# A change to a kernel

A Trainium2 kernel in Tile. Each change is traced through the code before it is run; then its result is given, and at the end why.

## The inputs

From the reference program:

~~~python
D_MODEL = 1024
BATCH = 1
SEQ = 256
DEPTH = 1
GRID_W = 64
CTX_LEN = 256
HEAD_DIM = 64
ATT_HEADS = 8
ATT_KV_HEADS = 2
ATT_GROUPS = ATT_HEADS // ATT_KV_HEADS
ATT_DIM = ATT_HEADS * HEAD_DIM
KV_DIM = ATT_KV_HEADS * HEAD_DIM
WINDOW = 128
BLOCK = 128
ROPE_BASE = 10000.0
ATT_SCALE = HEAD_DIM ** -0.5
NEG_INF = -1e30
RWKV_HEADS = 8
RWKV_DIM = RWKV_HEADS * HEAD_DIM
DECAY_LORA = 64
ICL_LORA = 64
GATE_LORA = 128
GN_EPS = 64e-5
N_EXPERTS = 32
TOP_K = 4
D_EXPERT = D_MODEL
SWIGLU_LIMIT = 7.0
SWIGLU_ALPHA = 1.702
MOE_BLOCK = 128
RMS_EPS = 1e-6
ATT_COLS = ATT_DIM + 2 * KV_DIM
RWKV_SIZES = (RWKV_DIM, RWKV_DIM, RWKV_DIM, DECAY_LORA, DECAY_LORA, ICL_LORA, ICL_LORA, GATE_LORA)
RWKV_COLS = sum(RWKV_SIZES)
RWKV_OFFSETS = tuple(int(o) for o in np.cumsum(RWKV_SIZES)[:-1])
GATE_COLS = 2 * D_MODEL
PROJ_COLS = ATT_COLS + RWKV_COLS + GATE_COLS
F32 = jnp.float32
kernel_name = 'hybrid_gqa_rwkv7_moe_diffusion_layer'
~~~

The reference program's inputs, by name, type and shape:

~~~text
x: float32 [1, 256, 1024]
c: float32 [1, 1024]
ctx: float32 [1, 256, 1024]
c_ctx: float32 [1024]
w_ada: float32 [1, 1024, 6144]
b_ada: float32 [1, 6144]
g_pre_mix: float32 [1, 1024]
g_post_mix: float32 [1, 1024]
g_pre_ffn: float32 [1, 1024]
g_post_ffn: float32 [1, 1024]
w_in: float32 [1, 1024, 4736]
b_in: float32 [1, 4736]
mu_prev: float32 [1, 1920]
mu_next: float32 [1, 1920]
att_sinks: float32 [1, 8]
w0_f: float32 [1, 512]
w0_b: float32 [1, 512]
w2_f: float32 [1, 64, 512]
w2_b: float32 [1, 64, 512]
a0_f: float32 [1, 512]
a0_b: float32 [1, 512]
a2_f: float32 [1, 64, 512]
a2_b: float32 [1, 64, 512]
g2: float32 [1, 128, 512]
k_k: float32 [1, 512]
k_a: float32 [1, 512]
r_k: float32 [1, 8, 64]
ln_x_w: float32 [1, 512]
ln_x_b: float32 [1, 512]
w_up_att: float32 [1, 512, 1024]
w_up_rwkv: float32 [1, 512, 1024]
w_out: float32 [1, 1024, 1024]
w_router: float32 [1, 1024, 32]
b_router: float32 [1, 32]
w_gate_up: float32 [1, 32, 1024, 2048]
b_gate_up: float32 [1, 32, 2048]
w_down: float32 [1, 32, 1024, 1024]
b_down: float32 [1, 32, 1024]
~~~

## The kernel

This version passes the check below. Parts that the changes do not touch are left out, as marked.

~~~python
import math
from contextlib import ExitStack
import concourse.bass as bass
import concourse.tile as tile
from concourse import mybir
from concourse._compat import with_exitstack
F32 = mybir.dt.float32
F32R = mybir.dt.float32r
I32 = mybir.dt.int32
AF = mybir.ActivationFunctionType
ALU = mybir.AluOpType
PSUM = bass.MemoryType.PSUM
AX = mybir.AxisListType
D = 1024
T = 256
NE = 32
HD = 64
ATT_SCALE = HD ** -0.5
GN_EPS = 64e-5
RMS_EPS = 1e-6
LIMIT = 7.0
ALPHA = 1.702
EH = math.exp(-0.5)
SLOT = 64
VAT = 12
K0, WL, AL, V0, KA, VA, R0, GL, Q0, G0 = 0, 4, 5, 6, 10, 11, 12, 16, 17, 21
NT_IN = 37
ENG = ("PE", "DVE", "Activation", "Pool")
FILL = dict(k0=2.91, k1=2.86, k=1.75, f0=5.3, f1=5.0, i0=0.7, j=0.5, j1=2.88, c1=2.0, c2=2.04, c3=2.4, d1=1.5, d2=2.58, c4=2.1, g=4.49)
_PC = {}
def _layout():
    o = 0
    for name, n in (("c", 16), ("bada", 16), ("gpre", 8), ("rb", 17), ("mup", 17), ("mun", 17),
                    ("qb", 4), ("kb", 2), ("w0", 8), ("a0", 8), ("kk", 4), ("ka", 4), ("rk", 4),
                    ("lnw", 4), ("lnb", 4), ("gb", 16)):
        _PC[name] = (o, n)
        o += n
    return o
NPC = _layout()
CO = {}
def _clayout():
    o = 0
    for name, n in (("bones", 128), ("cen", 128), ("rot", 128), ("cos", 256), ("sin", 256),
                    ("am0", 128), ("am1", 128), ("sm0", 128), ("sm1", 128), ("scan", 256), ("hb", 128)):
        CO[name] = (o, n)
        o += n
    o = 2048
    for name, n in (("ident", 128), ("one", 2), ("sel", 2), ("tri", 128)):
        CO[name] = (o, n)
        o += n
    return o
NCO = _clayout()
@with_exitstack
def kernel_body(ctx: ExitStack, tc: tile.TileContext, A, out, dbg=None, stop=None):
    nc = tc.nc
    PE, V, S, G = nc.tensor, nc.vector, nc.scalar, nc.gpsimd
    dma = nc.sync.dma_start
    def mm(o, lhsT, rhs, start=True, stop=True):
        PE.matmul(o, lhsT, rhs, start=start, stop=stop)
    def show(name, ap):
        if dbg is not None and name in dbg:
            dma(dbg[name], ap)
    psum = ctx.enter_context(tc.tile_pool(name="psum", bufs=1, space=PSUM))
    heap = ctx.enter_context(tc.tile_pool(name="heap", bufs=1))
    work = ctx.enter_context(tc.tile_pool(name="work", bufs=1))
    keep = ctx.enter_context(tc.tile_pool(name="keep", bufs=1))
    dram = ctx.enter_context(tc.tile_pool(name="dram", bufs=1, space=bass.MemoryType.DRAM))
    banks = {"pm": 4, "pf": 2, "pa": 2}
    works = {"wz": 4, "we": 5}
    def view(t, shape, p0=0):
        n = 1
        for d in shape[1:]:
            n *= d
        v = t[p0:p0 + shape[0], 0:n]
        if len(shape) == 3:
            v = v.rearrange("p (a b) -> p a b", b=shape[2])
        elif len(shape) == 4:
            v = v.rearrange("p (a b c) -> p a b c", b=shape[2], c=shape[3])
        return v
    def bank(tag, shape=(128, 512)):
        return view(psum.tile([128, 512], F32, tag=tag, name=tag, bufs=banks[tag]), shape)
    def U(slot, name, shape=(128, 2048)):
        return view(heap.tile([128, 2048], F32, tag="u" + slot, name=name), shape)
    def W(tag, name, shape):
        return view(work.tile([128, 520], F32, tag=tag, name=name, bufs=works[tag]), shape)
    def small(name, n, bufs=2):
        return work.tile([128, n], F32, tag=name, name=name, bufs=bufs)
    def split_hi(eng, hi, src):
        if eng is S:
            S.activation(hi.bitcast(F32R), src, AF.Copy)
        else:
            eng.tensor_copy(hi.bitcast(F32R), src)
    def split_lo(eng, lo, src, hi):
        eng.tensor_tensor(lo.bitcast(F32R), src, hi, op=ALU.subtract)
    def mm3(o, lhsT, rhs, start=True, stop=True):
        (ah, al_), (bh, bl) = ([t.bitcast(F32R) for t in q] for q in (lhsT, rhs))
        mm(o, ah, bl, start, False)
        mm(o, ah, bh, False, False)
        mm(o, al_, bh, False, stop)
    cst2 = keep.tile([128, 132], F32, name="cst2")
    pc = keep.tile([128, NPC], F32, name="pc")
    dma(pc, A["pcol"])
    dma(cst2, A["cst"][:, 2048:2180])
    xin = []
# ... lines 105 to 117 left out
    def C(name, a=0, b=None):
        o, n = CO[name]
        t = cst
        if o >= 2048:
            t, o = cst2, o - 2048
        return t[:, o + a:o + (n if b is None else b)]
    def P(name, i=0, n=None):
        o, m = _PC[name]
        return pc[:, o + i:o + i + (1 if n is None else n)]
    ident = C("ident")
    silu = keep.tile([128, 8, 2], F32, name="silu")
    cT = keep.tile([128, 8, 32], F32, name="cT")
# ... lines 130 to 132 left out
    V.tensor_scalar(silu, silu, 1.0, 0.5, op0=ALU.add, op1=ALU.mult)
    S.activation(small("ss", 2, 4)[:, 0:1], silu[:, 0, 0:1], AF.Sqrt)
    V.tensor_tensor(cT[:, :, 0:2], silu, cv, op=ALU.mult)
    def rms_scale(src, slot):
        junk = U(slot, "junk", (128, D))
        ss = small("ss", 2, 4)[:, 0:1]
        S.activation(junk, src, AF.Square, accum_out=ss)
        V.tensor_scalar(ss, ss, 1.0 / D, RMS_EPS, op0=ALU.mult, op1=ALU.add)
        S.activation(ss, ss, AF.Sqrt)
        V.reciprocal(ss, ss)
        return ss
    def mean_scale(ss):
        V.tensor_tensor(ss[:, 0:1], ss[:, 0:1], ss[:, 1:2], op=ALU.add)
        V.tensor_scalar(ss[:, 0:1], ss[:, 0:1], 1.0 / D, RMS_EPS, op0=ALU.mult, op1=ALU.add)
        S.activation(ss[:, 0:1], ss[:, 0:1], AF.Sqrt)
        V.reciprocal(ss[:, 0:1], ss[:, 0:1])
    hraw = [U(f"j{r}", "hraw", (128, 8, 256)) for r in range(2)]
    hT = [[U(f"h{2 * r + q}", f"h{r}{q}", (128, 8, 256)) for q in range(2)] for r in range(2)]
    region = ExitStack()
    region.enter_context(tc.manual_schedule(engines={mybir.EngineType.PE}))
    for i in range(4):
        rs = rms_scale(xin[i], "a5")
        V.tensor_scalar(xin[i], xin[i], rs, None, op0=ALU.mult)
# ... lines 156 to 158 left out
    def transposes(ks):
        for k in ks:
            tp = bank("pm", (128, 4, 128))
            for i in range(4):
                PE.transpose(tp[:, i, :], xin[i][:, k * 128:(k + 1) * 128], ident)
            tpv = tp.rearrange("p (r a) b -> p r (a b)", r=2)
            for r in (1, 0):
                if k % 2:
                    S.activation(hraw[r][:, k], tpv[:, r], AF.Copy)
                else:
                    V.tensor_copy(hraw[r][:, k], tpv[:, r])
    mod = keep.tile([128, 2, 8, 2], F32, name="mod")
    def modulation(q):
# ... lines 172 to 183 left out
        ba = P("bada", 0, 16).rearrange("p (j k) -> p j k", j=2)[:, :, ks]
        V.tensor_tensor(mod[:, :, ks], mtp, ba.unsqueeze(3).to_broadcast([128, 2, 2, 2]), op=ALU.add)
        gb = P("gpre", 2 * q, 2).unsqueeze(2).to_broadcast([128, 2, 2])
        V.scalar_tensor_tensor(mod[:, 1, ks], mod[:, 1, ks], 1.0, gb, op0=ALU.add, op1=ALU.mult)
        for k in range(2 * q, 2 * q + 2):
# ... lines 189 to 198 left out
    win = {}
    raws = [U(n, "raw", (128, 2, 1024)) for n in ("x0", "x1", "t0")]
    def prep(ti):
        if ti in win or ti >= NT_IN:
            return
        n = len(win)
        raw = raws[min(n // 2, 2)][:, n % 2]
        dma(raw, A["win"][ti])
        slot = ("w0", "w1", "a6", "a2", "q0", "a5", "x1")[n] if n < 7 else ("w0", "w1")[(n - 7) % 2]
        t = U(slot, "win", (128, 2, 1024))
        split_hi(S, t[:, 0], raw)
        split_lo((G, G, V, V, G, V)[n] if n < 6 else (G, V)[n % 2], t[:, 1], raw, t[:, 0])
        win[ti] = [t[:, q].rearrange("p (k c) -> p k c", c=128) for q in range(2)]
    def proj(ti, n, ps, ks):
        prep(ti)
        for k in ks:
            for r in range(n // 256):
                mm3(ps[:, r * 256:r * 256 + 256], [w[:, k] for w in win[ti]], [h[:, k] for h in hT[r]],
                    k == 0 and r == 0, k == 7 and r == n // 256 - 1)
        if 7 in ks:
            for t in range(ti + 1, ti + 4):
                if ti > 5:
                    prep(t)
    streams = []
    debt = [0.0]
    def fill(us):
        debt[0] = max(debt[0], 0.0) + us if debt[0] > 0 else debt[0] + us
        while debt[0] > 0 and streams:
            try:
                debt[0] -= next(streams[0])
            except StopIteration:
                streams.pop(0)
    def proj_g(ti, n, out, tag="pf"):
        ps = bank(tag, (128, n))
        step = 1024 // n
        for k in range(0, 8, step):
            proj(ti, n, ps, range(k, k + step))
            yield 1.35
        out.append(ps)
# ... lines 238 to 257 left out
    dpc = keep.tile([128, 66], F32, name="dpc")
# ... lines 259 to 269 left out
    hgb = keep.tile([128, 16], F32, name="hgb")
    V.tensor_scalar(hgb, P("gb", 0, 16), 0.5, None, op0=ALU.mult)
    sinks = keep.tile([128, 8], F32, name="sinks")
    dma(sinks, A["sinks"].partition_broadcast(128))
    def shifted_g(ti, n, dst):
        o = []
        yield from proj_g(ti, n, o)
        shifted(ti, n, dst, o[0])
    def shifted(ti, n, dst, ps):
        ns = n // 256
        zp = W("wz", "zp", (128, 2, 258))
        G.memset(zp[:, 0:ns, 0:258:257], 0.0)
        u = W("wz", "zu", (128, 512))
        psv = ps.rearrange("p (s t) -> p s t", t=256)
        uv = u[:, 0:n].rearrange("p (s t) -> p s t", t=256)
        S.activation(zp[:, 0:ns, 1:257], psv, AF.Identity, bias=P("rb", ti))
        S.activation(uv, psv, AF.Identity, bias=bc0[:, ti:ti + 1], scale=c0[:, ti:ti + 1])
        V.scalar_tensor_tensor(uv, zp[:, 0:ns, 0:256], P("mup", ti), uv, op0=ALU.mult, op1=ALU.add)
        V.scalar_tensor_tensor(dst.rearrange("p (s t) -> p s t", t=256), zp[:, 0:ns, 2:258], P("mun", ti), uv,
                               op0=ALU.mult, op1=ALU.add)
    dr_mod = dram.tile([4, 1024], F32, name="drmod")
    ada = {}
    def ada_tile(b, k, slot):
# ... lines 293 to 306 left out
        if k < 7:
            return
        mbg = [W("wz", "mbg", (128, 512)) for _ in range(2)]
        for i in range(2):
            dma(mbg[i], A["mrow"][b, i])
        ps = acc
# ... lines 313 to 316 left out
        V.tensor_tensor(mbg[0], ps, mbg[0], op=ALU.add)
        V.scalar_tensor_tensor(mbg[0], mbg[0], C("one", b, b + 1), mbg[1], op0=ALU.add, op1=ALU.mult)
        dma(dr_mod[2 * b:2 * b + 2].rearrange("a (h n) -> (a h) n", n=512), mbg[0][0:128:32])
    kf, nkk = U("a3", "kf", (128, 4, 512)), U("a4", "nkk", (128, 4, 512))
# ... lines 321 to 325 left out
    def ada_first():
        for k in range(8):
            yield from ada_tile(0, k, ("b0", "b1", "j0", "j1", "x0", "s1")[k % 6])
    def mix(a, b):
        todo = [a, b]
        while todo:
            for g in list(todo):
                try:
                    yield next(g)
                except StopIteration:
                    todo.remove(g)
    def chain_of(*gs):
        for g in gs:
            yield from g
# ... lines 340 to 345 left out
    ps = bank("pm")
    for j in range(4):
        sq = W("wz", "sq", (128, 512))
        S.activation(sq, kf[:, j], AF.Square, scale=P("kk", j))
        mm(ps[32 * j:32 * j + 32], C("bones", 0, 128)[:, 0:128:4], sq)
    fill(FILL["k1"])
    nrm = W("wz", "nrm", (128, 512))
    S.activation(nrm, ps, AF.Sqrt)
    S.activation(th, th, AF.Tanh)
    V.tensor_scalar(nrm, nrm, 1e-12, None, op0=ALU.max)
    nhi, nlo = (W("wz", n, (128, 512)) for n in ("nhi", "nlo"))
    hb = W("we", "hb", (128, 128))
    split_hi(G, hb, C("hb"))
# ... lines 359 to 364 left out
    for j in range(4):
        ps = bank("pm")
        js = slice(32 * j, 32 * j + 32)
        mm(ps, hb[js].bitcast(F32R), nlo[js].bitcast(F32R), True, False)
        mm(ps, hb[js].bitcast(F32R), nhi[js].bitcast(F32R), False, True)
        V.scalar_tensor_tensor(nkk[:, j], kf[:, j], nkkc[:, j:j + 1], ps, op0=ALU.mult, op1=ALU.mult)
    LCP = keep.tile([128, 4, 2, 8], F32, name="LCP")
    LCl = keep.tile([64, 2, 8, 8], F32, name="LCl")
# ... lines 373 to 375 left out
    dr_ch = dram.tile([2, 4, 128, 4, 448], F32, name="drch")
    dr_m = [dram.tile([2, 64, 8, 4, 64], F32, name=f"dm{s}") for s in range(2)]
    nfeat = [0]
    late = []
    def chunks(t):
        return t.rearrange("p (c t) -> p c t", t=64)
    def feat(s, j, d):
# ... lines 383 to 391 left out
        ps = bank("pm", (128, 2, 256))
# ... lines 393 to 401 left out
        E = W("we", "E", (128, 520))
# ... lines 403 to 431 left out
        for par in range(2):
# ... lines 433 to 435 left out
        ps = bank("pm", (128, 4, 128))
# ... lines 437 to 451 left out
        for par in range(2):
# ... lines 453 to 464 left out
        ps = bank("pm", (128, 256))
# ... lines 466 to 471 left out
    def rope(raw, dst):
        ps = bank("pf", (128, 256))
        mm(ps, C("rot"), raw)
        t = W("wz", "rt", (128, 256))
        V.tensor_tensor(t, ps, C("sin"), op=ALU.mult)
        G.tensor_tensor(dst, raw, C("cos"), op=ALU.mult)
        V.tensor_tensor(dst, dst, t, op=ALU.add)
# ... lines 479 to 489 left out
        ps = bank("pf", (128, 4, 128))
# ... lines 491 to 494 left out
    def att_queries():
        raw = []
        for j in range(5):
            if j < 4:
                o = []
                yield from proj_g(Q0 + j, 256, o)
                qraw = W("wz", "qraw", (128, 256))
                S.activation(qraw, o[0], AF.Identity, bias=qb8[:, j:j + 1], scale=ATT_SCALE)
                raw.append(qraw)
            if j > 0:
                rope(raw[j - 1], qT[:, j - 1, :])
                yield 0.4
    def last_state(s):
        a, b = (5 * s, 5 + 3 * s)
        for par in range(2):
            G.tensor_copy(LCl[:, :, par:8:2, a:b].rearrange("p d j c -> p j d c"),
                          LCP[par * 64:par * 64 + 64, :, :, a:b])
    def gate_low():
        yield from shifted_g(GL, 256, gl)
        S.activation(gl, gl, AF.Tanh, scale=0.5)
        V.tensor_scalar(gl, gl, 0.5, 0.5, op0=ALU.mult, op1=ALU.add)
    gates = [[(kf, nkk)[i // 4][:, i % 4, 256 - 256 * b:512 - 256 * b] for i in range(8)] for b in range(2)]
    def gate(b, i):
        o = []
        yield from proj_g(G0 + 8 * b + i, 256, o)
        sg = gates[b][i]
        S.activation(sg, o[0], AF.Tanh, bias=hgb[:, 8 * b + i:8 * b + i + 1], scale=0.5)
        G.tensor_scalar(sg, sg, 0.5, 0.5, op0=ALU.mult, op1=ALU.add)
# ... lines 523 to 536 left out
    def token_values(s, slot):
        cb0 = 4 - 4 * s
        xu = U(slot, f"xu{s}", (128, 8, 4, 64))
        for c2 in range(2):
            ps = bank("pm", (128, 4, 128))
            for j in range(4):
                PE.transpose(ps[:, j, :], vf[:, j, (cb0 + 2 * c2) * 64:(cb0 + 2 * c2 + 2) * 64], ident)
            for e in range(2):
                S.activation(xu[64:128, :, 2 * c2 + e, :],
                             ps[e * 64:e * 64 + 64].rearrange("p j (h v) -> p (j h) v", h=2), AF.Copy)
        return xu
# ... lines 548 to 570 left out
    dr_x = [dram.tile([2, 128, 32, 32], F32, name=f"dx{s}") for s in range(2)]
    def join(s, t1, t2):
# ... lines 573 to 585 left out
        Z = [W("we", "Z", (128, 16, 32)) for _ in range(2)]
# ... lines 587 to 605 left out
    rows = [slice(0, 64), slice(64, 128)]
    seen = set()
    def chain_step(s, i, fac, xu, Tt, nxt, first, last):
# ... lines 609 to 631 left out
        if s == 1:
            xs = W("we", "xs", (128, 2, 4, 64))
            for d in range(2):
                for par in range(2):
                    G.tensor_copy(xs[rows[par], d], xu[0:64, par:8:2, cs[d], :])
        fill(FILL["d1" if s else "c1"])
        for g, hs in enumerate(groups):
            u = bank("pm", (128, 4, 64))
            for q in range(4):
                for d in range(2):
                    h = 4 * g + q
                    mm(u[rows[d], q, :], Tt[rows[d], h * 4 + cs[d], :], p1s[rows[d], h, :])
            if first:
                S.activation(x0[0][:, hs], u[rows[0]], AF.Copy)
            else:
                V.tensor_copy(x0[0][:, hs], u[rows[0]])
            S.activation(x0[1][:, hs], u[rows[1]], AF.Copy)
        fill(FILL["d2" if s else "c2"])
        def states(g):
            xn = bank("pm", (128, 4, 64))
            for q in range(4):
                for d in range(2):
                    mm(xn[rows[d], q, :], fac(d, 4 * g + q)[1], xu[:, 4 * g + q, cs[d], :])
            return xn
        def write(g, xn):
            tile_n, cols_n = nxt
            for d in range(2):
                dst = tile_n[0:64, groups[g], cols_n[d], :]
                if ex[d] is not None:
                    V.tensor_tensor(dst, xn[rows[d]], ex[d][:, groups[g]], op=ALU.add)
                elif d == 0:
                    V.tensor_copy(dst, xn[rows[d]])
                else:
                    S.activation(dst, xn[rows[d]], AF.Copy)
        def sums(g):
            for d in range(2):
                for h in range(4 * g, 4 * g + 4):
                    j, par = divmod(h, 2)
                    pr = rows[par]
                    _, _, rside, r = fac(d, h)
                    mm(yp[pr, d, j, :], xs[pr, d, j, :], r, True, False)
                    mm(yp[pr, d, j, :], xu[:, h, cs[d], :], rside, False, True)
        xn = [None if last else states(g) for g in range(2)]
        if not last and (s == 0 or i != 1):
            for g in range(2):
                write(g, xn[g])
# ... lines 678 to 693 left out
    streams += [shifted_g(R0 + j, 256, rf[:, j]) for j in range(4)]
    feats(0, FILL["f0"], lambda i: list(ada_tile(1, i, "x1")))
    fill(1000.0)
    debt[0] = 0.0
    last_state(0)
    inv0 = inverse(0, U("h2", "Mu"), U("h3", "Xi"))
    streams += [gate_low(), att_queries()] + [gate(0, i) for i in range(8)]
    feats(1, FILL["f1"], lambda i: next(inv0, None) if i < 2 else None)
    last_state(1)
    bonv, ggate = ksum, rf
    def gate_rwkv():
        for j in range(4):
            ps = bank("pm", (128, 256))
            mm(ps, lora[:, 2, j * 128:(j + 1) * 128], gl)
            S.activation(ggate[:, j], ps, AF.Copy, scale=P("lnw", j))
            V.scalar_tensor_tensor(bonv[:, j], bonv[:, j], P("lnb", j), ps, op0=ALU.add, op1=ALU.mult)
    def parts(t, *ns):
        o = 0
        for n in ns:
            yield t[:, o:o + n]
            o += n
    attT = U("a6", "attT", (128, 2, 4, T))
    def attention():
        def scores(u):
# ... lines 718 to 725 left out
            for g in range(2):
                ps = bank("pa")
                mm(ps, qT[rows[g], j, qs], kT[rows[g]])
                V.tensor_tensor(ps[:, mc], ps[:, mc], C(f"am{qt}"), op=ALU.add)
                V.tensor_reduce(nmx[:, g:g + 1], ps, AX.X, ALU.max)
                V.tensor_scalar(nmx[:, g:g + 1], nmx[:, g:g + 1], sk[:, g:g + 1], -1.0, op0=ALU.max, op1=ALU.mult)
                S.activation(pt[:, g], ps, AF.Exp, bias=nmx[:, g:g + 1], accum_out=rsum[:, g:g + 1])
            V.tensor_tensor(es, sk, nmx, op=ALU.add)
# ... lines 734 to 736 left out
            for g in range(2):
                V.tensor_scalar(pt[:, g], pt[:, g], rsum[:, g:g + 1], None, op0=ALU.mult)
            return pb
        def turn(pb):
            pt, pT = view(pb[:, 0:1024], (128, 2, 512)), view(pb[:, 1024:2048], (128, 2, 4, 128))
            for g in range(2):
                ps = bank("pa", (128, 4, 128))
                for kc in range(4):
                    PE.transpose(ps[:, kc, :], pt[:, g, kc * 128:(kc + 1) * 128], ident)
                S.activation(pT[:, g], ps, AF.Copy)
        def values(u, pb):
            qt, j = divmod(u, 4)
            pT = view(pb[:, 1024:2048], (128, 2, 4, 128))
            ps = bank("pa", (128, 128))
            for kc in range(4):
                for g in range(2):
                    mm(ps[rows[g]], vt[:, kc, rows[g]], pT[:, g, kc], kc == 0, kc == 3)
            ts = slice(qt * 128, qt * 128 + 128)
            split_hi(S, attT[:, 0, j, ts], ps)
            split_lo(V, attT[:, 1, j, ts], ps, attT[:, 0, j, ts])
# ... lines 757 to 771 left out
    for q in late:
        dma(*q)
    xu0 = token_values(0, "x1")
    streams.append(mix(attention(), chain_of(*[gate(1, i) for i in range(8)])))
    fill(FILL["i0"] / 2)
    xu1 = token_values(1, "x0")
    fill(FILL["i0"] / 2)
    Tt0 = next(join0)
    def fac0(i):
        return lambda d, h: (sc0[d][:, h, (i, 3 - i)[d], :], bkt0[d][:, h, (i, 3 - i)[d], :], None, None)
    for i in range(4):
        nxt = (xu0, (i + 1, 2 - i)) if i < 3 else (xu1, (0, 3))
# ... lines 784 to 786 left out
    def prep_up(slot):
        i = len(wu)
        raw = raws[2][:, i % 2]
        dma(raw, A["wup"][:, i])
        t = U(slot, "wu", (128, 2, 1024))
        split_hi(S, t[:, 0], raw)
        split_lo((G, V)[i % 2], t[:, 1], raw, t[:, 0])
        wu.append((t[:, 0], t[:, 1]))
    mg = U("a1", "merged", (128, 8, 256))
    def up(b, t, src):
        ps = bank("pf", (128, 256))
        for k in range(4):
            mm3(ps, [w[:, t * 128:(t + 1) * 128] for w in wu[4 * b + k]], [src[:, q, k] for q in range(2)],
                k == 0, k == 3)
        if b == 0:
            V.tensor_tensor(gates[0][t], ps, gates[0][t], op=ALU.mult)
        else:
            V.tensor_tensor(mg[:, t], ps, gates[1][t], op=ALU.mult)
            G.tensor_tensor(mg[:, t], mg[:, t], gates[0][t], op=ALU.add)
    def up_att():
        for t in range(8):
            up(0, t, attT)
            yield 1.35
    def prep_ups():
        for slot in ("w0", "w1", "h0", "h1", "s0", "s1", "h2", "a2"):
            prep_up(slot)
        yield 0.0
    mcol = mod.rearrange("p a k r -> p (a k r)")[:, 0:24].rearrange("p (a k) -> p a k", k=8)
    x2t = U("q0", "x2", (128, 2, D))
    x2 = [x2t[:, i] for i in range(2)]
    def lines(src, k0, w, ps, first, last):
        tp = bank("pa", (128, 4, 128))
        for k in range(4):
            PE.transpose(tp[:, k], src[:, k * 128:(k + 1) * 128], ident)
        t = W("wz", "lT", (128, 4, 128))
        S.activation(t, tp, AF.Copy)
        yield 0.9
        for k in range(4):
            mm(ps, t[:, k], w[:, k0 + k], first and k == 0, last and k == 3)
        yield 0.4
    def logits_x():
        dma(mcol, dr_mod[0:3].rearrange("a (k p) -> p a k", p=128))
        dma(x2t, A["xc"][0:T].rearrange("(i p) d -> p i d", p=128))
        G.tensor_tensor(wrA, wr, mcol[:, 2].unsqueeze(2).to_broadcast([128, 8, NE]), op=ALU.mult)
        G.tensor_tensor(wrG, wrA, mcol[:, 0].unsqueeze(2).to_broadcast([128, 8, NE]), op=ALU.mult)
        for i in range(2):
            ps = bank("pf", (128, NE))
# ... lines 834 to 836 left out
        ps = bank("pf", (128, NE))
        for h in range(2):
            sfb = W("wz", "sfb", (128, 4, 128))
            G.tensor_copy(sfb, mcol[:, 1, 4 * h:4 * h + 4].unsqueeze(2).to_broadcast([128, 4, 128]))
            for k in range(4):
                mm(ps, sfb[:, k], wr[:, 4 * h + k], h == 0 and k == 0, h == 1 and k == 3)
            yield 0.4
        V.tensor_tensor(brr, ps, brr, op=ALU.add)
# ... lines 845 to 856 left out
    def fac1(ct):
        def f(d, h):
            j, par = divmod(h, 2)
            t = ct[d]
            return (t[:, j, par * 128:par * 128 + 64], t[:, j, 256 + par * 64:320 + par * 64],
                    t[:, j, par * 128 + 64:par * 128 + 128], t[rows[par], j, 384:448])
        return f
    yr = []
    def group_norm(c0, step):
        def part(t):
            return t.rearrange("p j (c t) -> p j c t", t=64)[:, :, c0:c0 + step + 1:step]
        ps = bank("pm")
        for j in range(4):
            mm(view(ps, (128, 4, 128))[:, j], C("cen"), part(yT)[:, j])
        ps = view(ps, (128, 4, 2, 64))
# ... lines 872 to 874 left out
        V.tensor_tensor(cen, ps, part(ggate), op=ALU.mult)
        yield 0.9
        ps = bank("pm", (128, 128))
# ... lines 878 to 889 left out
        V.tensor_tensor(cen, cen, part(bonv), op=ALU.add)
        if not yr:
            yr.append(U("x0", "yr", (128, 2, 4, T)))
        split_hi(S, part(yr[0][:, 0]), cen)
        split_lo(V, part(yr[0][:, 1]), cen, part(yr[0][:, 0]))
        yield 0.9
    for i in range(4):
        ct = []
        for d in range(2):
            t = U((("x1", "j1"), ("b0", "b1"))[i % 2][d], "ct", (128, 4, 448))
            dma(t, dr_ch[d, (i, 3 - i)[d]])
            ct.append(t)
# ... lines 902 to 917 left out
    dr_x2 = dram.tile([T, D], F32, name="drx2")
# ... lines 919 to 922 left out
    rt = keep.tile([128, 2, 3, NE], F32, name="rt")
    posm, mask, gate = rt[:, :, 0], rt[:, :, 1], rt[:, :, 2]
    lg = small("lg", 2 * NE, 1).rearrange("p (i e) -> p i e", i=2)
    ss, Lm, mc = {}, {}, {}
    def outp(i, h, *others):
# ... lines 928 to 934 left out
        if h == 0:
            ss[i] = small("ss", 2, 4)
            Lm[i] = bank("pf", (128, NE))
        S.activation(W("wz", "mj", (128, 512)), mx, AF.Square, accum_out=ss[i][:, h:h + 1])
        mc[i, h] = W("we", "mc", (128, 512))
        S.activation(mc[i, h], mx, AF.Copy)
        V.tensor_tensor(m1[i][:, hs], mx, Gm[:, hs], op=ALU.mult)
    def logits(i, h):
        yield
        yield from lines(mc[i, h], 4 * h, wrG, Lm[i], h == 0, h == 1)
    def norms(i):
        s2 = small("ss", 2, 4)
        for h in range(2):
            hs = slice(h * 512, h * 512 + 512)
            V.scalar_tensor_tensor(x2[i][:, hs], m1[i][:, hs], ss[i][:, 0:1], x2[i][:, hs], op0=ALU.mult, op1=ALU.add)
            S.activation(W("wz", "mj", (128, 512)), x2[i][:, hs], AF.Square, accum_out=s2[:, h:h + 1])
            (G, V)[h].tensor_tensor(hf[i][:, hs], x2[i][:, hs], Af[:, hs], op=ALU.mult)
        l = lg[:, i]
        V.scalar_tensor_tensor(l, Lm[i], ss[i][:, 0:1], Lx[:, i], op0=ALU.mult, op1=ALU.add)
        mean_scale(s2)
        return s2
    def finish(i, s2, h):
        hs = slice(h * 512, h * 512 + 512)
        t = hf[i][:, hs]
        if h == 0:
            S.activation(t, t, AF.Copy, scale=s2[:, 0:1])
            G.tensor_tensor(t, t, Sf[:, hs], op=ALU.add)
        else:
            V.scalar_tensor_tensor(t, t, s2[:, 0:1], Sf[:, hs], op0=ALU.mult, op1=ALU.add)
    def top4(i, s2):
        l = lg[:, i]
        V.scalar_tensor_tensor(l, l, s2[:, 0:1], brr, op0=ALU.mult, op1=ALU.add)
        m8 = small("m8", 8)
        V.max(m8, l)
        V.tensor_copy(m4[i][:, 0:4], m8[:, 0:4])
        r = small("rep", NE)
        V.match_replace(r, m4[i], l, -3.0e38)
        V.tensor_tensor(mask[:, i], r, l, op=ALU.not_equal)
        V.tensor_scalar(l, l, m8[:, 0:1], None, op0=ALU.subtract)
    def places(i):
        ps = bank("pm", (128, NE))
        if i == 1:
            mm(ps, ones, mask[:, 0], True, False)
        mm(ps, tri, mask[:, i], i == 0, True)
        V.scalar_tensor_tensor(posm[:, i], ps, 1.0, mask[:, i], op0=ALU.add, op1=ALU.mult)
    wring = ["b0", "b1", "x1", "j1", "j0", "c", "a2", "t0", "h2", "x0", "a3", "a4", "w0", "w1", "h0", "h1", "a1", "q0",
             "h3"]
    nw = [0]
    wtiles = {}
    wfree = list(wring)
    wslot = {}
    def load_weights(e, t, slot, start, row):
        w = U(slot, "wx", (128, 2, 1024) if t >= 8 else (128, 2048))
        src = A["wgu"][row, t] if t < 8 else A["wdn"][row, t - 8]
        if t < 8:
            start(w, src if start is dma else src.rearrange("o p c -> (o p) c"))
        else:
            start(w, src if start is dma else src.rearrange("o p a c -> (o p) a c"))
        wtiles[e, t] = w
        wslot[e, t] = slot
    wseq = [(e - t // 8, t) for e in range(NE + 1) for t in range(12) if (e > 0 or t < 8) and (e < NE or t >= 8)]
    def load_next(n=NE):
        for e, t in wseq[nw[0]:nw[0] + min(n, len(wfree))]:
            load_weights(e, t, wfree.pop(0), dma, e)
            nw[0] += 1
    def used(e, ts):
        wfree.extend(wslot[e, t] for t in ts)
    def select(e, n):
        oh = W("we", "oh", (128, 2, n * SLOT))
        for i in range(2):
            V.tensor_tensor(oh[:, i].rearrange("p (n s) -> p n s", s=SLOT), iota.unsqueeze(1).to_broadcast([128, n, SLOT]),
                            posm[:, i, e:e + n].unsqueeze(2).to_broadcast([128, n, SLOT]), op=ALU.is_equal)
        return oh
    region.close()
    region.enter_context(tc.manual_schedule(engines={getattr(mybir.EngineType, n) for n in ENG}))
    m4 = [small("m4", 8) for _ in range(2)]
    for i in range(2):
        G.memset(m4[i], -3.0e38)
    iota = keep.tile([128, SLOT], F32, name="iota")
    G.iota(iota, pattern=[[1, SLOT]], base=1, channel_multiplier=0, allow_small_or_imprecise_dtypes=True)
    ones = W("we", "ones", (128, 128))
    G.memset(ones, 1.0)
    outp(0, 0)
    outp(0, 1, logits(0, 0))
    outp(1, 0, logits(0, 1))
    mean_scale(ss[0])
    s2 = norms(0)
    top4(0, s2)
    finish(0, s2, 0)
    finish(0, s2, 1)
    load_next(12)
    outp(1, 1, logits(1, 0))
    g = logits(1, 1)
    next(g)
    mean_scale(ss[1])
    for _ in g:
        pass
    s2 = norms(1)
    top4(1, s2)
    finish(1, s2, 0)
    finish(1, s2, 1)
    places(0)
    places(1)
    oh = select(0, 4)
    dma(dr_x2.rearrange("(i p) d -> p i d", p=128), x2t)
    show("hf", hft)
    region.close()
    gs = small("gs", 2, 1)
    S.activation(lg, lg, AF.Exp)
    V.tensor_tensor(lg, lg, mask, op=ALU.mult)
    V.tensor_reduce(gs, lg, AX.X, ALU.add)
    V.reciprocal(gs, gs)
    V.tensor_tensor(gate, lg, gs.unsqueeze(2).to_broadcast([128, 2, NE]), op=ALU.mult)
    ps = bank("pm", (128, NE))
    for i in range(2):
        mm(ps, ones, mask[:, i], i == 0, i == 1)
    vend, vfirst = keep.tile([128, 2, NE], F32, name="vb").rearrange("p a e -> a p e")
    nv = keep.tile([1, 1], I32, name="nv")
    V.tensor_scalar(vfirst, ps, float(SLOT), None, op0=ALU.is_gt)
    for b in (2, 3):
        V.scalar_tensor_tensor(vfirst, ps, float(b * SLOT), vfirst, op0=ALU.is_gt, op1=ALU.add)
    V.tensor_tensor_scan(vend, ones[:, 0:NE], vfirst, 0.0, ALU.mult, ALU.add)
    V.tensor_tensor(vfirst, vend, vfirst, op=ALU.subtract)
    V.tensor_copy(nv, vend[0:1, NE - 1:NE])
    show("rt", rt)
    if stop == "router":
        return
    load_next()
    bgu = W("we", "bgu", (128, 2, NE, 8))
    dma(bgu, A["bgu"])
    scr = U("s0", "scr", (128, 4, 512))
    y = U("a5", "y", (128, 2, D))
    G.memset(y, 0.0)
    def add_biases():
        bdn = [W("we", "bdn", (32, 512)) for _ in range(2)]
        for h in range(2):
            G.dma_start(bdn[h], A["bdn"][:, h * 512:(h + 1) * 512])
        for i in range(2):
            ps = bank("pf", (32, 128))
            PE.transpose(ps, gate[:, i], ident)
            gT = W("wz", "gT", (32, 128))
            V.tensor_copy(gT, ps)
            for h in range(2):
                ps = bank("pa")
                mm(ps, gT, bdn[h])
                V.tensor_tensor(y[:, i, h * 512:(h + 1) * 512], ps, y[:, i, h * 512:(h + 1) * 512], op=ALU.add)
    def gather(oh, dst):
        w = oh.shape[2]
        per = 512 // w
        for k0 in range(0, 8, per):
            n = min(per, 8 - k0)
            ps = bank("pa", (128, n, w))
            for k in range(n):
                for i in range(2):
                    mm(ps[:, k, :], hf[i][:, (k0 + k) * 128:(k0 + k + 1) * 128], oh[:, i], i == 0, i == 1)
            S.activation(dst[:, k0:k0 + n], ps, AF.Copy)
    def ffn_up(e, xT, dst, bias):
        gu = [bank("pm"), bank("pm")]
        for k in range(8):
            for m in range(2):
                for h in range(2):
                    c = m * 1024 + h * 512
                    mm(gu[m][h * 64:h * 64 + 64], xT[:, k], wtiles[e, k][:, c:c + 512], k == 0, k == 7)
        gus = [W("wz", f"gus{m}", (128, 512)) for m in range(2)]
        S.activation(gus[0], gu[0], AF.Copy)
        V.tensor_copy(gus[1], gu[1])
        f = []
        for m in range(2):
            ps = bank("pf", (128, 4, 128))
            for b in range(4):
                PE.transpose(ps[:, b, :], gus[m][:, b * 128:(b + 1) * 128], ident)
            t = W("wz", f"f{m}", (128, 8, 64))
            V.tensor_tensor(t, ps.rearrange("p b (h s) -> p (b h) s", h=2),
                            bias[:, m].unsqueeze(2).to_broadcast([128, 8, 64]), op=ALU.add)
            f.append(t)
        g, u = f
        V.tensor_scalar(g, g, LIMIT, None, op0=ALU.min)
        V.tensor_scalar(u, u, LIMIT, -LIMIT, op0=ALU.min, op1=ALU.max)
        sg = W("wz", "sgm", (128, 8, 64))
        S.activation(sg, g, AF.Tanh, scale=0.5 * ALPHA)
        V.scalar_tensor_tensor(sg, sg, 1.0, g, op0=ALU.add, op1=ALU.mult)
        V.scalar_tensor_tensor(dst.rearrange("p (k s) -> p k s", s=64), u, 1.0, sg, op0=ALU.add, op1=ALU.mult)
    def ffn_down(e, hT, yt, par, both=False):
        hT = hT.rearrange("p (b h s) -> p b h s", h=2, s=64)
        dn = bank("pa")
        for k in range(8):
            hh, b = divmod(k, 4)
            for n in range(2):
                ro = (n ^ par) * 64
                mm(dn[ro:ro + 64], hT[:, b, hh], wtiles[e, 8 + k // 2][:, k % 2, n * 512:(n + 1) * 512], k == 0, k == 7)
        pr = slice(par * 64, par * 64 + 64)
        for n in range(2):
            ro = (n ^ par) * 64
            if n == 1 and both:
                V.tensor_scalar(yt[n][pr], dn[ro:ro + 64], 0.5, None, op0=ALU.mult)
            else:
                S.activation(yt[n][pr], dn[ro:ro + 64], AF.Copy, scale=0.5)
    def token_gates(og, rows):
        ps = bank("pf", (128, 2, 128))
        for i in range(2):
            PE.transpose(ps[0:rows, i], og[:, i], ident)
        gt = W("wz", "gt", (128, 2, 128))
        S.activation(gt[0:rows], ps[0:rows], AF.Copy)
        return gt[0:rows]
    def pair_gates(e):
        og = W("we", "og", (128, 2, 2 * SLOT))
        for i in range(2):
            for n in range(2):
                V.tensor_scalar(og[:, i, n * SLOT:(n + 1) * SLOT], iota, posm[:, i, e + n:e + n + 1],
                                gate[:, i, e + n:e + n + 1], op0=ALU.is_equal, op1=ALU.mult)
        return token_gates(og, 128)
    def combine(gt, yt):
        for i in range(2):
            for n in range(2):
                ps = bank("pa")
                mm(ps, gt[:, i], yt[n])
                V.tensor_tensor(y[:, i, n * 512:(n + 1) * 512], ps, y[:, i, n * 512:(n + 1) * 512], op=ALU.add)
    spb = hgb
    spo = cT.rearrange("p k r -> p (k r)").rearrange("p (q i s) -> p q i s", q=2, s=SLOT)
    NV = T * 4 // SLOT - 1
    nvr = nc.values_load_multi_w_load_instructions(nv[0:1, 0:1], min_val=0, max_val=NV)[1][0]
    kept = []
    def further(v=0):
        with tc.If(nvr > v):
            q = W("wz", "vq", (128, 512))
            hot, t, g, at = q[:, 0:NE], *(q[:, a:a + 64].rearrange("p (i e) -> p i e", i=2) for a in (64, 128)), q[:, 192:192 + NE]
            col = q[:, 256:264]
            ev = col[:, 4:5].bitcast(I32)
            V.tensor_scalar(hot, vend, float(v), None, op0=ALU.is_gt)
            V.scalar_tensor_tensor(hot, vfirst, float(v), hot, op0=ALU.is_le, op1=ALU.mult)
            hot2 = hot.unsqueeze(1).to_broadcast([128, 2, NE])
            G.iota(at, pattern=[[1, NE]], base=0, channel_multiplier=0, allow_small_or_imprecise_dtypes=True)
            V.tensor_tensor(at, at, hot, op=ALU.mult)
            V.tensor_reduce(col[:, 5:6], at, AX.X, ALU.add)
            V.tensor_copy(ev, col[:, 5:6])
            er = nc.values_load_multi_w_load_instructions(ev[0:1], [mybir.EngineType.Pool], min_val=0, max_val=NE - 1)[1][0]
            for i in range(12):
                load_weights(NE + v, i, kept[i % len(kept)], G.dma_start, bass.ds(er, 1))
            V.scalar_tensor_tensor(t, vfirst.unsqueeze(1).to_broadcast([128, 2, NE]), float(SLOT), posm, op0=ALU.mult, op1=ALU.add)
            V.tensor_tensor(t, t, hot2, op=ALU.mult)
            V.tensor_reduce(col[:, 0:2], t, AX.X, ALU.add)
            V.tensor_scalar(col[:, 0:2], col[:, 0:2], -float(SLOT * (v + 1)), None, op0=ALU.add)
            V.tensor_tensor(g, gate, hot2, op=ALU.mult)
            V.tensor_reduce(col[:, 2:4], g, AX.X, ALU.add)
            for i in range(2):
                V.tensor_scalar(spo[:, 0, i], iota, col[:, i:i + 1], None, op0=ALU.is_equal)
                V.tensor_scalar(spo[:, 1, i], iota, col[:, i:i + 1], col[:, 2 + i:3 + i], op0=ALU.is_equal, op1=ALU.mult)
            bias = spb[:, 0:16].rearrange("p (m k) -> p m k", m=2)
            bw = W("wz", "bw", (128, 512)).rearrange("p (m k e) -> p m k e", m=2, e=NE)
            for m in range(2):
                V.tensor_tensor(bw[:, m], bgu[:, m].rearrange("p e k -> p k e"), hot.unsqueeze(1).to_broadcast([128, 8, NE]), op=ALU.mult)
                V.tensor_reduce(bias[:, m], bw[:, m], AX.X, ALU.add)
            x1 = scr[:, 3].rearrange("p (k s) -> p k s", s=64)
            gather(spo[:, 0], x1)
            ffn_up(NE + v, x1, scr[:, 2], bias)
            y1 = [W("wz", f"y1{n}", (128, 512)) for n in range(2)]
            ffn_down(NE + v, scr[:, 2], y1, 0)
            combine(token_gates(spo[:, 1], 64), [t[0:64] for t in y1])
            if v + 1 < NV:
                further(v + 1)
    xT = U("s1", "xT", (128, 8, 256))
    for e in range(NE):
        r = e % 4
        if e == 0 or e == 2:
            gather(oh[:, :, e * 64:e * 64 + 128], xT[:, :, e * 64:e * 64 + 128])
        ffn_up(e, xT[:, :, r * 64:r * 64 + 64], scr[:, e % 2], bgu[:, :, e])
        used(e, range(8))
        load_next(8)
        if e > 0:
            if e % 2 == 1:
                yt = [W("we", "yt", (128, 512)) for _ in range(2)]
            ffn_down(e - 1, scr[:, (e - 1) % 2], yt, (e - 1) % 2)
            if e % 2 == 0:
                combine(pair_gates(e - 2), yt)
            used(e - 1, range(8, 12))
            if e == VAT:
                kept += [wfree.pop() for _ in range(3)]
            load_next()
            if e == VAT:
                further()
            if e == VAT + 3:
                wfree.extend(kept)
        if e == 4:
            add_biases()
        if r == 3 and e < NE - 1:
            oh = select(e + 1, 4)
            gather(oh, xT)
    x2t = U("j0", "x2b", (128, 2, D))
    dma(x2t, dr_x2.rearrange("(i p) d -> p i d", p=128))
    Gf = U("c", "Gf", (128, D))
    dma(Gf, dr_mod[3:4].partition_broadcast(128))
    gt = pair_gates(NE - 2)
    region.enter_context(tc.manual_schedule(engines={getattr(mybir.EngineType, n) for n in ENG}))
    S.activation(small("ss", 2, 4)[:, 0:1], gt[:, 0, 0:1], AF.Sqrt)
    yp = [[bank("pm") for n in range(2)] for i in range(2)]
    for i in range(2):
        for n in range(2):
            mm(yp[i][n], ident, y[:, i, n * 512:(n + 1) * 512], True, False)
    ffn_down(NE - 1, scr[:, 1], yt, 1, True)
    ss = [small("ss", 2, 4) for i in range(2)]
    for i in range(2):
        for n in range(2):
            hs = slice(n * 512, n * 512 + 512)
            mm(yp[i][n], gt[:, i], yt[n], False, True)
            S.activation(W("wz", "mj", (128, 512)), yp[i][n], AF.Square, accum_out=ss[i][:, n:n + 1])
            V.tensor_tensor(y[:, i, hs], yp[i][n], Gf[:, hs], op=ALU.mult)
        mean_scale(ss[i])
        for n in range(2):
            hs = slice(n * 512, n * 512 + 512)
            V.scalar_tensor_tensor(y[:, i, hs], y[:, i, hs], ss[i][:, 0:1], x2t[:, i, hs], op0=ALU.mult, op1=ALU.add)
            dma(out[i * 128:(i + 1) * 128, hs], y[:, i, hs])
    region.close()
def pack(inputs):
    import numpy as np
    f = np.float32
    g = {k: np.asarray(v) for k, v in inputs.items()}
    def cols(v):
        return np.asarray(v).reshape(-1, 128).T
    o = {}
    o["xc"] = np.concatenate([g["x"][0], g["ctx"][0]], 0)
    qperm = np.concatenate([np.arange(h * 64, h * 64 + 64) for j in range(4) for h in (j, j + 4)])
# ... lines 1256 to 1292 left out
    def put(name, v):
        a, n = CO[name]
        cst[:, a:a + n] = v
# ... lines 1296 to 1322 left out
    put("hb", (i[:, None] % 32 == 16 * (i[None, :] // 64)))
    one = np.zeros((128, 2), f)
    one[[0, 32], 1] = 1.0
    put("one", one)
    put("sel", i[:, None] % 32 == np.arange(2)[None, :])
    o["cst"] = cst
    mr = np.zeros((2, 2, 128, 512), f)
    bb = g["b_ada"][0][2048:].reshape(2, 4, 512)
    gg = np.stack([g["g_post_mix"][0], np.ones(1024, f), g["g_pre_ffn"][0], g["g_post_ffn"][0]]).reshape(2, 4, 512)
    for j in range(4):
        mr[:, 0, 32 * j] = bb[:, j]
# ... lines 1334 to 1344 left out
    o["wdn"] = np.ascontiguousarray(g["w_down"][0].reshape(32, 4, 2, 128, 1024).transpose(0, 1, 3, 2, 4))
    bgu = g["b_gate_up"][0].reshape(32, 2, 4, 128, 2)
    o["bgu"] = bgu.transpose(3, 4, 0, 2, 1).reshape(128, 2, 32, 8)
    o["bdn"] = g["b_down"][0]
    return {k: np.ascontiguousarray(v, dtype=f) for k, v in o.items()}
def kernel(**inputs):
    import concourse.bacc as bacc
# ... lines 1352 to 1354 left out
    for name, a in pack(inputs).items():
        arrays[f"in_{name}_dram"] = a
        args[name] = nc.dram_tensor(f"in_{name}_dram", a.shape, mybir.dt.from_np(a.dtype), kind="ExternalInput").ap()
    out = nc.dram_tensor("out_0_dram", (T, D), F32, kind="ExternalOutput").ap()
    with tile.TileContext(nc) as tc:
        kernel_body(tc, args, out)
    r = run_bass_kernel_spmd(nc, [arrays], core_ids=[0])
    return r.results[0]["out_0_dram"].reshape(1, T, D)
~~~

## The check

Each version is built for the chip and then run in the instruction-level simulator with its race detector on. The run must end, and the outputs must be finite and agree with the reference within bounds. A version can fail by a data race, a semaphore race, a deadlock, NaN or inf, wrong values, a read of memory that it has not written, or a refusal by the build. The simulator fills memory that was never written with NaN and refuses most reads of bytes that still belong to an earlier tile. Tile gives a tile its slot at its first write; tiles of one tag take their slots in the order in which the code first writes them, while other ready work may be reordered; a deadlock over slots is found when the kernel is built. The race detector takes semaphore waits and drains, with what follows from them, as order. Queue order serves between TensorE's matmuls and transposes, except in the row-tile case below; on another engine it does not order a compute instruction's write after an earlier compute instruction's read, whatever the distance. It also counts as data races, when nothing orders them, two engines on one PSUM bank and 32-partition quadrant, reads included; two matmuls from different row tiles of one tiling mode into one bank and quadrant; and two Pool instructions in which different Q7 cores both read or both write the same 16 partitions, the cores being counted from each operand's start partition. A wait on an engine's compute instruction covers its earlier compute instructions. Most reads of SBUF or PSUM bytes last written under another tensor's name are refused, padding included.

## Change 1, to the kernel above

~~~diff
--- before.py
+++ after.py
@@ -22,7 +22,9 @@
 ALPHA = 1.702
 EH = math.exp(-0.5)
 SLOT = 64
-VAT = 12
+TWO = 12
+VAT = 14
+FREE = 4
 K0, WL, AL, V0, KA, VA, R0, GL, Q0, G0 = 0, 4, 5, 6, 10, 11, 12, 16, 17, 21
 NT_IN = 37
 ENG = ("PE", "DVE", "Activation", "Pool")
@@ -982,20 +984,20 @@
     nw = [0]
     wtiles = {}
     wfree = list(wring)
+    rows = {}
     wslot = {}
     def load_weights(e, t, slot, start, row):
         w = U(slot, "wx", (128, 2, 1024) if t >= 8 else (128, 2048))
         src = A["wgu"][row, t] if t < 8 else A["wdn"][row, t - 8]
-        if t < 8:
-            start(w, src if start is dma else src.rearrange("o p c -> (o p) c"))
-        else:
-            start(w, src if start is dma else src.rearrange("o p a c -> (o p) a c"))
+        if not isinstance(row, int):
+            src = src.rearrange("o p c -> (o p) c" if t < 8 else "o p a c -> (o p) a c")
+        start(w, src)
         wtiles[e, t] = w
         wslot[e, t] = slot
     wseq = [(e - t // 8, t) for e in range(NE + 1) for t in range(12) if (e > 0 or t < 8) and (e < NE or t >= 8)]
     def load_next(n=NE):
         for e, t in wseq[nw[0]:nw[0] + min(n, len(wfree))]:
-            load_weights(e, t, wfree.pop(0), dma, e)
+            load_weights(e, t, wfree.pop(0), dma, rows[e] if e in rows else e)
             nw[0] += 1
     def used(e, ts):
         wfree.extend(wslot[e, t] for t in ts)
@@ -1048,14 +1050,12 @@
     ps = bank("pm", (128, NE))
     for i in range(2):
         mm(ps, ones, mask[:, i], i == 0, i == 1)
-    vend, vfirst = keep.tile([128, 2, NE], F32, name="vb").rearrange("p a e -> a p e")
-    nv = keep.tile([1, 1], I32, name="nv")
-    V.tensor_scalar(vfirst, ps, float(SLOT), None, op0=ALU.is_gt)
+    vend, vfirst, voff, idf = (pc[:, a * NE:a * NE + NE] for a in range(4))
+    more = keep.tile([128, NE], F32, name="more")
+    V.tensor_scalar(more, ps, float(SLOT), None, op0=ALU.is_gt)
     for b in (2, 3):
-        V.scalar_tensor_tensor(vfirst, ps, float(b * SLOT), vfirst, op0=ALU.is_gt, op1=ALU.add)
-    V.tensor_tensor_scan(vend, ones[:, 0:NE], vfirst, 0.0, ALU.mult, ALU.add)
-    V.tensor_tensor(vfirst, vend, vfirst, op=ALU.subtract)
-    V.tensor_copy(nv, vend[0:1, NE - 1:NE])
+        V.scalar_tensor_tensor(more, ps, float(b * SLOT), more, op0=ALU.is_gt, op1=ALU.add)
+    G.iota(idf, pattern=[[1, NE]], base=0, channel_multiplier=0, allow_small_or_imprecise_dtypes=True)
     show("rt", rt)
     if stop == "router":
         return
@@ -1152,9 +1152,60 @@
     spb = hgb
     spo = cT.rearrange("p k r -> p (k r)").rearrange("p (q i s) -> p q i s", q=2, s=SLOT)
     NV = T * 4 // SLOT - 1
-    nvr = nc.values_load_multi_w_load_instructions(nv[0:1, 0:1], min_val=0, max_val=NV)[1][0]
+    place = pc[:, 4 * NE:4 * NE + 2]
     kept = []
-    def further(v=0):
+    ids = keep.tile([1, NE], I32, name="ids")
+    nv = keep.tile([1, 1], I32, name="nv")
+    def arrange():
+        q = W("wz", "aq", (128, 512))
+        hot, rest, s = (q[:, a * NE:a * NE + NE] for a in range(3))
+        col = q[:, 128:192]
+        one = q[:, 192:192 + NE]
+        sw = W("wz", "sw", (128, 512))
+        G.memset(one, 1.0)
+        V.tensor_scalar(s, more, 0.0, None, op0=ALU.is_gt)
+        G.memset(hot, 0.0)
+        V.tensor_tensor_scan(hot[:, FREE:NE], one[:, FREE:NE], s[:, FREE:NE], 0.0, ALU.mult, ALU.add)
+        V.scalar_tensor_tensor(hot[:, FREE:NE], hot[:, FREE:NE], 1.0, s[:, FREE:NE], op0=ALU.is_equal, op1=ALU.mult)
+        V.tensor_reduce(col[:, 0:1], hot, AX.X, ALU.add)
+        V.scalar_tensor_tensor(hot[:, TWO:TWO + 1], hot[:, TWO:TWO + 1], 1.0, col[:, 0:1], op0=ALU.add, op1=ALU.subtract)
+        V.tensor_scalar(rest, hot, -1.0, 1.0, op0=ALU.mult, op1=ALU.add)
+        def swap(a, n):
+            h, r = (t.unsqueeze(1).to_broadcast([128, n, NE]) for t in (hot, rest))
+            w = sw[:, 0:n * NE].rearrange("p (n e) -> p n e", e=NE)
+            was = col[:, 0:n]
+            V.tensor_tensor(w, a, h, op=ALU.mult)
+            V.tensor_reduce(was, w, AX.X, ALU.add)
+            V.tensor_tensor(w, a[:, :, TWO:TWO + 1].to_broadcast([128, n, NE]), h, op=ALU.mult)
+            V.tensor_tensor(a, a, r, op=ALU.mult)
+            V.tensor_tensor(a, a, w, op=ALU.add)
+            V.tensor_copy(a[:, :, TWO], was)
+        swap(idf.unsqueeze(1), 1)
+        V.tensor_copy(ids, idf[0:1])
+        swap(more.unsqueeze(1), 1)
+        swap(posm, 2)
+        swap(gate, 2)
+        for m in range(2):
+            swap(bgu[:, m].rearrange("p e k -> p k e"), 8)
+        V.tensor_scalar(more[:, TWO:TWO + 1], more[:, TWO:TWO + 1], -1.0, 0.0, op0=ALU.add, op1=ALU.max)
+        V.tensor_tensor_scan(vend, one, more, 0.0, ALU.mult, ALU.add)
+        V.tensor_tensor(vfirst, vend, more, op=ALU.subtract)
+        V.tensor_copy(voff, vfirst)
+        V.tensor_scalar(voff[:, TWO:TWO + 1], voff[:, TWO:TWO + 1], -1.0, None, op0=ALU.add)
+        V.tensor_copy(nv, vend[0:1, NE - 1:NE])
+        regs = nc.values_load_multi_w_load_instructions(ids[0:1, FREE:NE], [mybir.EngineType.SP], min_val=0, max_val=NE - 1)[1]
+        for e in range(FREE, NE):
+            rows[e] = bass.ds(regs[e - FREE], 1)
+    def second(par):
+        o = spo[:, par]
+        for i in range(2):
+            V.tensor_scalar(place[:, i:i + 1], posm[:, i, TWO:TWO + 1], -float(SLOT), None, op0=ALU.add)
+            if par:
+                V.tensor_scalar(o[:, i], iota, place[:, i:i + 1], gate[:, i, TWO:TWO + 1], op0=ALU.is_equal, op1=ALU.mult)
+            else:
+                V.tensor_scalar(o[:, i], iota, place[:, i:i + 1], None, op0=ALU.is_equal)
+        return o
+    def further(nvr, v=0):
         with tc.If(nvr > v):
             q = W("wz", "vq", (128, 512))
             hot, t, g, at = q[:, 0:NE], *(q[:, a:a + 64].rearrange("p (i e) -> p i e", i=2) for a in (64, 128)), q[:, 192:192 + NE]
@@ -1163,14 +1214,13 @@
             V.tensor_scalar(hot, vend, float(v), None, op0=ALU.is_gt)
             V.scalar_tensor_tensor(hot, vfirst, float(v), hot, op0=ALU.is_le, op1=ALU.mult)
             hot2 = hot.unsqueeze(1).to_broadcast([128, 2, NE])
-            G.iota(at, pattern=[[1, NE]], base=0, channel_multiplier=0, allow_small_or_imprecise_dtypes=True)
-            V.tensor_tensor(at, at, hot, op=ALU.mult)
+            V.tensor_tensor(at, idf, hot, op=ALU.mult)
             V.tensor_reduce(col[:, 5:6], at, AX.X, ALU.add)
             V.tensor_copy(ev, col[:, 5:6])
             er = nc.values_load_multi_w_load_instructions(ev[0:1], [mybir.EngineType.Pool], min_val=0, max_val=NE - 1)[1][0]
             for i in range(12):
                 load_weights(NE + v, i, kept[i % len(kept)], G.dma_start, bass.ds(er, 1))
-            V.scalar_tensor_tensor(t, vfirst.unsqueeze(1).to_broadcast([128, 2, NE]), float(SLOT), posm, op0=ALU.mult, op1=ALU.add)
+            V.scalar_tensor_tensor(t, voff.unsqueeze(1).to_broadcast([128, 2, NE]), float(SLOT), posm, op0=ALU.mult, op1=ALU.add)
             V.tensor_tensor(t, t, hot2, op=ALU.mult)
             V.tensor_reduce(col[:, 0:2], t, AX.X, ALU.add)
             V.tensor_scalar(col[:, 0:2], col[:, 0:2], -float(SLOT * (v + 1)), None, op0=ALU.add)
@@ -1191,13 +1241,20 @@
             ffn_down(NE + v, scr[:, 2], y1, 0)
             combine(token_gates(spo[:, 1], 64), [t[0:64] for t in y1])
             if v + 1 < NV:
-                further(v + 1)
+                further(nvr, v + 1)
     xT = U("s1", "xT", (128, 8, 256))
     for e in range(NE):
         r = e % 4
         if e == 0 or e == 2:
             gather(oh[:, :, e * 64:e * 64 + 128], xT[:, :, e * 64:e * 64 + 128])
+        if e == 2:
+            add_biases()
+            arrange()
         ffn_up(e, xT[:, :, r * 64:r * 64 + 64], scr[:, e % 2], bgu[:, :, e])
+        if e == TWO:
+            x1 = scr[:, 3].rearrange("p (k s) -> p k s", s=64)
+            gather(second(0), x1)
+            ffn_up(e, x1, scr[:, 2], bgu[:, :, e])
         used(e, range(8))
         load_next(8)
         if e > 0:
@@ -1206,16 +1263,17 @@
             ffn_down(e - 1, scr[:, (e - 1) % 2], yt, (e - 1) % 2)
             if e % 2 == 0:
                 combine(pair_gates(e - 2), yt)
+            if e == TWO + 1:
+                y1 = [W("wz", f"y1{n}", (128, 512)) for n in range(2)]
+                ffn_down(TWO, scr[:, 2], y1, 0)
+                combine(token_gates(second(1), 64), [t[0:64] for t in y1])
             used(e - 1, range(8, 12))
             if e == VAT:
                 kept += [wfree.pop() for _ in range(3)]
             load_next()
             if e == VAT:
-                further()
-            if e == VAT + 3:
+                further(nc.values_load_multi_w_load_instructions(nv[0:1, 0:1], min_val=0, max_val=NV)[1][0])
                 wfree.extend(kept)
-        if e == 4:
-            add_biases()
         if r == 3 and e < NE - 1:
             oh = select(e + 1, 4)
             gather(oh, xT)
~~~

### Trace

1. The hunks, in order.
 - Constants: `TWO = 12`, `VAT = 14`, `FREE = 4`.
 - `rows = {}`, `load_weights` and `load_next`: a row may be a register slice on SP; tags of `wring`.
 - Counts: `vend, vfirst, voff, idf` become columns 0..127 of `pc`; new keep tile `more`; iota into `idf`.
 - `place` is `pc[:, 128:130]`; new `ids`, moved `nv`; new `arrange` (tag wz, twice) and `second` (`spo`, `place`).
 - `further` takes `nvr`, and uses `idf` and `voff`.
 - Loop: `add_biases` and `arrange` at e=2; a second `ffn_up` at e=12 into `scr[:, 2]`; a second down at e=13; `further` at e=14, `kept` returned at once.

2. Does `rows = {}` break the earlier `rows = [slice(0, 64), slice(64, 128)]`? It is the same function variable, and closures see the new one. Printed users are `chain_step`, `fac1`, and `values` and `scores` in `attention`; their streams belong to phases written before this line. `token_gates` has its own parameter `rows`. `outp`, `logits`, `norms`, `finish`, `top4`, `places` and `lines` run later; their printed parts have no `rows`. Some lines of `outp`, and those that drain the streams, are left out, so this closes for printed code only.

3. Are the `rows[e]` entries set before they are used? `wseq` runs (0,0-7), (1,0-7), (0,8-11), (2,0-7), (1,8-11), (3,0-7), (2,8-11), (4,0-7). With 19 slots: 12, then 7 loads reach (0,10). At e=0, 8 more reach (2,6). At e=1, 8 reach (3,2), then 4 reach (3,6). At e=2 `arrange()` runs first, then `load_next(8)` loads (3,7), (2,8-11), (4,0-2). Expert 4 is the first with a register row, and `FREE = 4` matches.

4. Is the swap right? With s=1 where `more` > 0, the scan gives a running count from column 4; `is_equal 1` times s leaves only the first such expert. `hot[TWO]` becomes hot+1−sum: 1 if there is none, 1 if it is expert 12, otherwise 0. Columns 0..3 come from the memset. In `swap`, `was` is a[h]; w carries a[TWO] at h; a times `rest` plus w, then column TWO gets `was`. With h=12 the value returns unchanged. Products with 0 and 1 are exact, and all sources are finite. Shapes: n=8 makes w 256 of 512 columns, `was` 8 of 64. `one` is columns 192..223, clear of `col` at 128..191.

5. Are all parties swapped consistently? `idf`, `more`, `posm`, `gate` and both halves of `bgu` are. `ids` is copied after the swap of `idf`. The uses of experts 0..3 made already are unaffected. `select(4, 4)` is at e=3, after it. `add_biases` needs the original order for `bdn`, and it precedes `arrange()` in code, so Tile puts its transposes of `gate` before the writes.

6. Chunk arithmetic. Expert 12 takes positions 1..64 through `pair_gates`, 65..128 through `second` (position−64 against iota 1..64). `more[TWO]` drops by one, floored at 0; `voff` there is vfirst−1. In `further` at v=vfirst, t=(vfirst−1)·64+pos−64(vfirst+1)=pos−128, the third chunk. Other experts give pos−64. A token not routed has pos 0 and falls at or below 0, so nothing matches. If `more` was 0 for all, `second` gives zeros and the FFN yields finite bias-only rows with zero gates.

7. Tag we, 5 buffers, at e=2 with `bdn` moved earlier: `bgu`, `oh`, two `yt` from e=1 and two `bdn` would be six. The last read of `oh` is `gather(oh[:, :, e * 64:e * 64 + 128], ...)` at the head of e=2, before `add_biases`. So the second `bdn` waits only for that gather, which depends on no `bdn`; the live peak is then five. `og` of `pair_gates(0)` follows the release of `bdn`. `ones` had its last read in the count matmul; the scan now uses `one`. No cycle.

8. Tag wz, 4 buffers: `aq` and `sw` live together, two. At e=13 `y1` twice plus `gt` is three. The second `ffn_up` rotates the same five short-lived tiles as any. Fine.

9. Is `pc` free for reuse? NPC is 16+16+8+51+4+2+8+8+20+16 = 149, so columns up to 129 exist. Printed uses of `P(` all belong to earlier phases, and remaining reads are tracked under the same tile name, so a write waits. `voff` and `place` are written before they are read; `idf` by the iota before `arrange`. The keep pool loses `vb` (256 B) and gains `more` and `ids` (128 B each): no growth.

10. `scr`: the loop uses planes 0 and 1. Plane 3 takes x1 at e=12, plane 2 the second hidden state, read at e=13; `further` reuses both at e=14, later. `spo` plane 0 is written in full at e=12, plane 1 at e=13. `gather` with w=64 has per=8, one bank of 8·64=512 fp32, one matmul output inside a bank.

11. Are the weights alive? Both `ffn_up` calls precede `used(12, range(8))`; `ffn_down(TWO, ...)` precedes `used(e - 1, range(8, 12))` at e=13.

12. Kept slots: at e=14 four are free, three are kept, one load reaches (16,3). After `further` they return. At e=15 `wfree` has 3+8=11; 8 loads reach (16,7) and (15,8-11); then 4 more freed makes 7, reaching (17,6). So `ffn_up(16)` and `ffn_down(15)` at e=16 find their tiles. Each of those tags has one buffer, so SP loads into those slots wait for the If's last readers.

13. Registers: 28 values stay on SP from e=2, plus `nvr` from e=14, by which time those for experts 4 to 15 have no further loads. The Trainium skill does not say how many registers a sequencer has. Loading `ids[0:1, FREE:NE]` as int32 on one partition has the form of the `nv` load. The source slice `A["wgu"][row, t]` keeps a leading 1 and is rearranged as the Pool path was; a plain copy without cast is legal from SP, and that queue is HWDGE by the Trainium skill's DMA page. This stays the main open point, a possible build refusal.

14. Engine legality: the new V operations read at most one PSUM operand (`ps` with `more` in SBUF); Pool touches only SBUF (memset, iota). The fp32 writes to `idf`, and conversion of whole numbers under 32 to int32, are exact. Same-engine scalar pointers (`place`, `col`) need waits, since a DRAIN does not protect a read after a write (VectorE page); Tile generates them from the tracked tiles.

15. Weighing: no printed line gives a fault. The riskiest new access is the register-addressed weight load; it closes on `arrange()` standing before the first load of expert 4. Remaining doubt is the 28 SP registers and the rebinding of `rows` in hidden lines. The forecast is a pass.

Verdict before the run: it passes the check (chance of passing: 80 in 100).

### Result

The version passed the check. It also gave the right result on a Trainium2 chip.

## Why change 1 passed

A near version deadlocked:

~~~text
DeadlockException: Deadlock detected!
Tile bdn_5172 (needed by I-5174, InstDMACopy from kernel.py::1071) is waiting for a slot of tag 'we' of pool 'work' (bufs=5); all of that tag's slots are held by bdn_5171, bgu_4966, oh_4933, yt_5142, yt_5143.
Tile wx_5579 (needed by I-5580, InstDMACopy from kernel.py::994) is waiting for a slot of tag 'ub1' of pool 'heap' (bufs=1); all of that tag's slots are held by wx_5054.
Tile wx_5581 (needed by I-5582, InstDMACopy from kernel.py::994) is waiting for a slot of tag 'ux1' of pool 'heap' (bufs=1); all of that tag's slots are held by wx_5056.
[cut]
~~~

From that version to this one:

~~~diff
--- before.py
+++ after.py
@@ -1248,4 +1248,7 @@
         if e == 0 or e == 2:
             gather(oh[:, :, e * 64:e * 64 + 128], xT[:, :, e * 64:e * 64 + 128])
+        if e == 2:
+            add_biases()
+            arrange()
         ffn_up(e, xT[:, :, r * 64:r * 64 + 64], scr[:, e % 2], bgu[:, :, e])
         if e == TWO:
@@ -1272,7 +1275,4 @@
                 further(nc.values_load_multi_w_load_instructions(nv[0:1, 0:1], min_val=0, max_val=NV)[1][0])
                 wfree.extend(kept)
-        if e == 1:
-            add_biases()
-            arrange()
         if r == 3 and e < NE - 1:
             oh = select(e + 1, 4)
~~~

The easiest place to break is tag `we`, with 5 buffers. At e=2 it still holds `bgu` and the two `yt` of e=1, which `combine(pair_gates(e - 2), yt)` needs later. `oh` is held until `gather(oh[:, :, e * 64:e * 64 + 128], ...)` has read its second half at e=2. The two `bdn` would make six.

The passing version writes `add_biases()` after that gather, so the gather depends on no `bdn`. `oh` can be released, and `bgu`, two `yt` and two `bdn` make exactly five.

The near version called `add_biases()` under `if e == 1:`, after `yt` was taken and before the e=2 gather. Its message says just that: bdn_5172 waits while bdn_5171, bgu_4966, oh_4933, yt_5142 and yt_5143 hold all five slots. The message does not name what holds the gather back. Likely it is tag `pa`: the gather's bank comes after the banks of `mm(ps, gT, bdn[h])`, and tiles of one tag are first written in code order. The matmul for h=1 needs the missing `bdn`, so the circle closes. The `wx` waits in the message are likely consequences.

The deciding rule, slots at first write and in code order within a tag, comes from the stated check; the message shows the full tag.

The trace in hindsight. The forecast was right, and step 7 decided it: it counted six candidates for five buffers and closed them on the gather standing before `add_biases`. It did not mention the `pa` order, which likely closes the near version's circle.

Step 13 is false in "those for experts 4 to 15 have no further loads". After e=14 the loads have reached (16,3), and (15,8-11) follow at e=15, as step 12 itself lists; only experts 4 to 14 are finished.

The slot walks of steps 3 and 12 and the 149 columns of step 9 recount correctly. The result settles the doubts about SP registers, the register-addressed loads and the rebinding of `rows`. Step 2 rested partly on left-out lines, step 13 on an unstated register limit.

To carry over. When a block that takes buffers of a full Tile tag is moved, count the live tiles of that tag at its new place. Check that the last reader of the tile to be released stands before the block in code, including the order of the PSUM tag that both use.
